# A change to a kernel

A Trainium2 kernel in raw Bass. Each change is traced through the code before it is run; then its result is given, and at the end why.

## The inputs

From the reference program:

~~~python
D_MODEL = 1024
BATCH = 1
SEQ = 512
DEPTH = 2
N_MIXERS = 2
MIX_WIDTH = D_MODEL
X_WIDTH = D_MODEL // 4
N_X_HEADS = 4
X_HEAD_DIM = X_WIDTH // N_X_HEADS
SEQ_MIX_WIDTH = MIX_WIDTH - X_WIDTH
LIN_HEAD_DIM = 128
N_LIN_HEADS = SEQ_MIX_WIDTH // LIN_HEAD_DIM
CONV_WIDTH = 4
CHUNK = 64
SB_HEAD_DIM = 64
N_SB_HEADS = SEQ_MIX_WIDTH // SB_HEAD_DIM
SB_BLOCK = 128
N_MEM = 256
D_FF = 4 * D_MODEL
EPS = 1e-6
N_A_LAYERS = (DEPTH + 1) // 2
N_B_LAYERS = DEPTH // 2
IN_A = 4 * SEQ_MIX_WIDTH + 2 * N_LIN_HEADS + X_WIDTH
IN_B = 3 * SEQ_MIX_WIDTH + X_WIDTH
DEPTH_2 = 1
HG_HEADS = 8
HG_DK = 128
HG_DV = D_MODEL // HG_HEADS
HG_KW = HG_HEADS * HG_DK
HG_VW = HG_HEADS * HG_DV
HG_CHUNK = 32
CONV_WIDTH_2 = D_MODEL
CONV_K = 31
IN_SIZES = (HG_KW, HG_KW, HG_VW, HG_VW, CONV_WIDTH_2, CONV_WIDTH_2, D_MODEL, D_MODEL)
IN_SPLITS = tuple(int(s) for s in np.cumsum(IN_SIZES)[:-1])
N_IN = sum(IN_SIZES)
PEER_HEADS = 8
PEER_NKEYS = 128
PEER_EXPERTS = PEER_NKEYS * PEER_NKEYS
def setup_inputs(seed=0):
    out = dict(first_inputs(seed))
    for name, value in second_inputs(seed + 1).items():
        if name != "x":
            out[name + "_2"] = value
    return out
def setup_inputs(seed=0):
    import zlib
    import numpy as np
    out = dict(_drawn_inputs(seed))
    spreads = {}
    factors = {'mem_norm': 3.521,
     'dt_bias_a': 8.0,
     'ada_b_2': 7.698,
     'norm1_g_2': 8.0,
     'lb_logits_2': 3.765,
     'hg_norm_g_2': 8.0,
     'conv_b_2': 64.0,
     'conv_ln_g_2': 64.0,
     'conv_ln_b_2': 64.0,
     'norm2_g_2': 40.023,
     'final_g_2': 7.812}
    for name, (base, spread) in spreads.items():
        noise = np.random.default_rng([zlib.crc32(name.encode()), seed]).standard_normal(out[name].shape)
        drawn = base * np.exp(spread * noise) if base else spread * noise
        out[name] = jnp.asarray(drawn.astype(out[name].dtype))
    for name, factor in factors.items():
        out[name] = (out[name] * factor).astype(out[name].dtype)
    return out
~~~

## The kernel

This version passes the check below. Parts that the changes do not touch are left out, as marked.

~~~python
from contextlib import ExitStack
import concourse.bass as bass
from concourse import mybir
F32 = mybir.dt.float32
F32R = mybir.dt.float32r
U32 = mybir.dt.uint32
ALU = mybir.AluOpType
ACT = mybir.ActivationFunctionType
AX_X = mybir.AxisListType.X
P = 128
SEQ = 512
D = 1024
DT = D // P
TT = SEQ // P
DEPTH = 2
XW = D // 4
XT = XW // P
# ... lines 18 to 21 left out
LH = MW // P
# ... lines 23 to 25 left out
NMEM = 256
# ... lines 27 to 32 left out
PH = 8
NKEY = 128
TOPK = 16
HP = 2 * PH
RING = 4
UNIT_K = 8
UNIT_N = 256
QUARTERS = 4
QT = FF // P // QUARTERS
HALVES = 4
GATHER = 16
class Tile:
    def __init__(self, sem, n, bank, use):
        self.sem, self.n, self.bank, self.use = sem, n, bank, use
class Unit:
    def __init__(self, u, src, cols):
        self.u, self.slot, self.load = u, u % RING, u // RING + 1
        self.src, self.cols = src, cols
def build(nc, a, out):
    ctx = ExitStack()
    with ctx:
        def sb(name, shape, dt=F32):
            return ctx.enter_context(nc.sbuf_tensor(name, shape, dt))
        def sem(name):
            return ctx.enter_context(nc.semaphore(name))
        ring = sb("weight_ring", [P, RING, UNIT_K * UNIT_N])
        X = sb("residual", [P, DT, SEQ])
        H = sb("normed", [P, DT, SEQ])
# ... lines 61 to 79 left out
        VT = (sum(n for _, n in VROWS) + P - 1) // P
        vec = sb("vector_columns", [P, VT * P])
        ada = sb("ada", [P, 6, DT])
        c_col = sb("silu_c", [P, DT])
# ... lines 84 to 86 left out
        memk = sb("mem_keys", [P, DEPTH, XT, NMEM])
# ... lines 88 to 91 left out
        psum = [ctx.enter_context(nc.psum_tensor(f"bank{i}", [P, 512], F32)) for i in range(8)]
        voff = {}
# ... lines 94 to 102 left out
        landed = [sem(f"weights_landed{i}") for i in range(RING)]
        half_done = sem("half_unit_done")
        psum_full = sem("psum_full")
        bank_out = [sem(f"bank_read{i}") for i in range(8)]
# ... lines 107 to 113 left out
        count = {"aux": 0, "unit": 0}
        uses = [0] * 8
        units = []
        def aux(bank):
            count["aux"] += 1
            uses[bank] += 1
            return Tile(psum_full, count["aux"], bank, uses[bank])
        def unit(src, cols=UNIT_N):
            u = Unit(len(units), src, cols)
            units.append(u)
            return u
        def half_tile(u, half, bank):
            uses[bank] += 1
            return Tile(half_done, 2 * u.u + half + 1, bank, uses[bank])
        def k_major(w):
            return w.rearrange("(k p) n -> p k n", p=P)
        def column_units(w, first, n):
            us = [unit(k_major(w)[:, :, first + UNIT_N * j:first + UNIT_N * (j + 1)]) for j in range(n)]
            return us, [half_tile(u, h, (2 * j + h) % 4) for j, u in enumerate(us) for h in range(2)]
# ... lines 133 to 135 left out
        norms = [aux(4)]
        kv_units, key_tiles, value_tiles = [], [], []
        for l in range(DEPTH):
            uk = unit(k_major(a["w_mem_kv"][l])[:, :, 0:XW])
            uv = unit(k_major(a["w_mem_kv"][l])[:, :, XW:2 * XW])
            kv_units.append((uk, uv))
# ... lines 142 to 149 stand in the diff
                c["turn"].append([aux(6), aux(7)])
                if x + 1 < XH:
                    c["sc"].append([aux(4), aux(5)])
# ... lines 153 to 169 left out
                    m["units"], m["up_tiles"], m["down_tiles"] = uu + du, ut, dt
# ... lines 171 to 180 left out
        memq_tiles = [[half_tile(uses_q, h, 2 + h) for h in range(2)]]
        l2_sums = [aux(4 + i % 4) for i in range(2 * LH)]
        tok_turn = aux(6)
        cross = [plan_cross()]
# ... lines 185 to 191 stand in the diff
                for j in range(GH):
                    if lv:
                        if lv < LEVELS - 1:
                            tx.append(aux(2 * j))
# ... lines 196 to 201 stand in the diff
                d["vturn"].append(aux(2 * j + 1))
            for j in range(GH):
# ... lines 204 to 224 left out
        mlps = [plan_mlp(0)]
# ... lines 226 to 273 left out
        hg[HH - 1]["kv"], hg[HH - 1]["o"] = aux(6), aux(7)
        zga_units, zga_tiles = column_units(w2, Z_GA, D // UNIT_N)
# ... lines 276 to 286 stand in the diff
            row_sums.append([aux(i) for i in range(2)])
            peer_back.append([aux(2 + i) for i in range(2)])
            if n + 2 < TT:
                peer_scores.append([aux(4 + i) for i in range(HP // 4)])
# ... lines 291 to 348 left out
        merged_f = hk_f
        mod_gain = sb("modulated_gain", [P, 2, DT])
        pq_f = region(0, HP)
        key_rows = arena[:, F2:F2 + HP * P].rearrange("p (i d) -> p i d", d=P)
        rows = arena[:, HP * SEQ:HP * SEQ + GATHER * D].rearrange("p (s d) -> p s d", d=D)
        keys_t, score_s, work_a, work_b = [ring[:, i, :] for i in range(4)]
        h_tok = Y[:, :, :].rearrange("p a n -> p (a n)").rearrange("p (t d) -> p t d", d=D)
        y_acc = H[:, :, :].rearrange("p a n -> p (a n)").rearrange("p (t d) -> p t d", d=D)
        tk = sqb[:, :, :].rearrange("p a n -> p (a n)")
        top_v = tk[:, 0:HP * TOPK].rearrange("p (i k) -> p i k", k=TOPK)
        top_i = tk[:, HP * TOPK:2 * HP * TOPK].bitcast(U32).rearrange("p (i k) -> p i k", k=TOPK)
        top_f = tk[:, 2 * HP * TOPK:3 * HP * TOPK].rearrange("p (i k) -> p i k", k=TOPK)
        NE = PH * TOPK
# ... lines 362 to 365 left out
        e_first, e_second = rs[:, 2 * NE:3 * NE], rs[:, 3 * NE:4 * NE]
        gates = [rs[:, (4 + i) * NE:(5 + i) * NE] for i in range(2)]
        experts = [rs[:, (6 + i) * NE:(7 + i) * NE].bitcast(U32) for i in range(2)]
        expert_w = sb("expert_weight", [P, NE])
# ... lines 370 to 376 stand in the diff
        gate_pass = sb("gate_pass", [P, 1])
        gate_sum = sb("gate_sum", [P, 2, PH])
# ... lines 379 to 411 left out
        ada_ready = sem("ada_ready")
# ... lines 413 to 431 left out
        id_ready = sem("expert_ids_ready")
        soft_in = sem("gate_logits_ready")
        soft_out = sem("gate_exp_ready")
        row_landed = [sem(f"row_landed{i}") for i in range(GATHER)]
        ids_copied = sem("row_ids_copied")
        pass_done = sem("slots_passed")
        row_free = sem("row_free")
        odd_free = sem("odd_row_free")
        diag_ready = sem("diagonals_ready")
        dots_taken = sem("dots_kept")
# ... lines 442 to 448 left out
        def full(eng, t):
            eng.wait_ge(t.sem, t.n)
        def have(eng, t):
            eng.wait_ge(bank_out[t.bank], t.use)
        def free(pe, t):
            if t.use > 1:
                pe.wait_ge(bank_out[t.bank], t.use - 1)
        pre_mlp = [2, 4]
        class Chain:
            def __init__(self, eng, s):
                self.eng, self.s, self.n = eng, s, 0
# ... lines 460 to 463 left out
            def link(self, ins):
                self.eng.wait_ge(self.s, self.mark(ins))
            def wait(self, n):
                self.eng.wait_ge(self.s, n)
# ... lines 468 to 475 left out
        def blk(ap, n):
            return ap[:, n * P:(n + 1) * P]
# ... lines 478 to 484 left out
        for name, _ in VROWS:
# ... lines 486 to 496 left out
        @block.sync
        def _(sp):
            sp.dma_start(x_rows, a["x"].rearrange("o (t p) d -> p (o t) d", p=P)).then_inc(s_x, 16)
            sp.dma_start(mem_rows, a["mem"].rearrange("o (t p) d -> p (o t) d", p=P)).then_inc(s_mem, 16)
            def load(u):
                if u.u >= RING:
                    sp.wait_ge(half_done, 2 * (u.u - RING + 1))
                sp.dma_start(ring[:, u.slot, 0:u.src.shape[1] * u.cols].rearrange("p (k n) -> p k n", n=u.cols),
                             u.src).then_inc(landed[u.slot], 16)
            def load_mlp(l):
                up, down = k_major(a["w_up"][l]), k_major(a["w_down"][l])
                with sp.Fori(0, QUARTERS) as i:
                    for j, u in enumerate(mlps[l]["units"]):
                        src = (up[:, :, bass.ds(i * (4 * UNIT_N) + j * UNIT_N, UNIT_N)] if j < 4 else
                               down[:, bass.ds(i * QT, QT), (j - 4) * UNIT_N:(j - 3) * UNIT_N])
                        sp.wait_ge(half_done, i * 16 + 2 * (u.u - RING + 1))
                        sp.dma_start(ring[:, u.slot, :].rearrange("p (k n) -> p k n", n=UNIT_N),
                                     src).then_inc(landed[u.slot], 16)
            for u in units[:mlps[0]["first"]]:
                load(u)
            load_mlp(0)
            for u in units[mlps[0]["first"] + 8 * QUARTERS:mlps[1]["first"]]:
                load(u)
            load_mlp(1)
            for u in units[mlps[1]["first"] + 8 * QUARTERS:]:
                load(u)
            for t in ya_tiles:
                have(sp, t)
            sp.dma_start(key_rows, a["peer_keys_2"].rearrange("o h s n d -> n (o h s) d")).then_inc(s_keys, 16)
            for n in range(TT):
                have(sp, out_turn[n][0])
                have(sp, out_turn[n][1])
                sp.dma_start(out[0, n * P:(n + 1) * P, :], h_tok[:, n, :]).then_inc(stored, 16)
            sp.wait_ge(stored, 16 * TT)
        @block.gpsimd
        def _(pool):
# ... lines 533 to 553 left out
            for g, d in enumerate(delta):
                for lv in range(LEVELS):
                    for j in range(GH):
                        if lv == 0:
                            have(pool, d["prep"][j][3])
                        else:
                            full(pool, d["X"][lv - 1][j])
                            if lv == 1:
                                pool.wait_ge(unit_ready, g * GH + j + 1)
# ... lines 563 to 580 left out
            for h in range(HH):
                for lv in range(LEVELS):
                    half = 1 << lv
# ... lines 584 to 590 left out
                    pool.tensor_tensor(dif[:, :, half:], b[:, :, half:], mid, ALU.subtract).then_inc(h_sub, 1)
# ... lines 592 to 596 left out
            phase = 0
            for n in range(TT):
                for table in (a["peer_u_2"][0], a["peer_v_2"][0]):
                    if phase % 2 == 0 and n:
                        pool.wait_ge(odd_free, PH + n * NE // 2)
                    with pool.Fori(0, PH // 2) as i:
                        pool.wait_ge(pass_done, i * 9 + (phase * 36 + 1))
                        pool.wait_ge(id_ready, i + (n * (PH // 2) + 1))
                        pool.tensor_tensor(gate_pass[:], zeros[:, 0:1], zeros[:, 0:1], ALU.add).then_inc(pass_done, 1)
# ... lines 606 to 624 left out
        def _(pe):
            nrm = [0]
            def norm_sum(t, width=SEQ, sq=None):
                i = nrm[0]
                nrm[0] += 1
                free(pe, t)
                for k in range(DT):
                    pe.wait_ge(sq_ready, DT * i + k + 1)
                    m = pe.matmul(psum[t.bank][:, 0:width], ones[:], sq[:, k, :] if sq is not None else
                                  sqb[:, k % 2, 0:width], start=k == 0, stop=k == DT - 1)
                    if k < DT - 1:
                        m.then_inc(sq_used, 1)
                    else:
                        m.then_inc(psum_full, 1)
            def block_of(u, k, c, n=P):
                return ring[:, u.slot, k * u.cols + c:k * u.cols + c + n]
            def project(us, tiles, rhs, width=SEQ, ready=None):
                for j, u in enumerate(us):
                    pe.wait_ge(landed[u.slot], 16 * u.load)
                    for h in range(2):
                        t = tiles[2 * j + h]
                        free(pe, t)
                        for k in range(DT):
                            if ready and j == 0 and h == 0:
                                ready(k)
                            m = pe.matmul(psum[t.bank][:, 0:width], block_of(u, k, h * P), rhs[:, k, :],
                                          start=k == 0, stop=k == DT - 1)
                        m.then_inc(half_done, 1)
            pre = [0]
            def normed(k):
                pe.wait_ge(norm_out, DT * pre[0] + k + 1)
            def turn(t, parts):
                free(pe, t)
                at = 0
                for src in parts:
                    r, c = src.shape
                    m = pe.transpose(psum[t.bank][0:c, at:at + r], src, ident[0:r, 0:r])
                    at += r
                m.then_inc(psum_full, 1)
            def cross_attention(l):
                c = cross[l]
                q, kk, vv = memq_of[l], memk[:, l], memv[:, l]
                def scores(x):
                    r = slice((x % 2) * XD, (x % 2) * XD + XD)
                    for b in range(2):
# ... lines 670 to 675 left out
                        m.then_inc(psum_full, 1)
# ... lines 677 to 679 left out
                for x in range(XH):
# ... lines 681 to 692 left out
                    m.then_inc(psum_full, 1)
            def head_sums(tiles, base):
                for i, t in enumerate(tiles):
                    free(pe, t)
                    pe.wait_ge(hs_ready, base + i + 1)
                    pe.matmul(psum[t.bank][:], ones[:], sqb[:, i % 2, :], start=True, stop=True).then_inc(psum_full, 1)
            def split_product(u, h, w, t, a_hi, a_lo, ready):
# ... lines 700 to 705 left out
                m.then_inc(half_done, 1)
            def mlp(l):
                m = mlps[l]
                with pe.Fori(0, QUARTERS) as i:
                    for j, u in enumerate(m["units"]):
                        up = j < 4
                        a_hi, a_lo = (in_hi, in_lo) if up else (hid_hi, hid_lo)
                        for h in range(2):
# ... lines 714 to 716 left out
                            def ready(k):
# ... lines 718 to 736 left out
            for l in range(DEPTH):
                uk, uv = kv_units[l]
                project([uk], key_tiles[l], mem_n, NMEM, normed if l == 0 else None)
                pe.wait_ge(landed[uv.slot], 16 * uv.load)
                for n in range(2):
                    t = value_tiles[l][n]
                    free(pe, t)
                    for k in range(DT):
                        m = pe.matmul(psum[t.bank][:, 0:XW], mem_n[:, k, n * P:(n + 1) * P], block_of(uv, k, 0, XW),
# ... lines 746 to 760 stand in the diff
            pe.wait_ge(landed[head_unit.slot], 16 * head_unit.load)
            for h, t in enumerate(head_tiles):
                free(pe, t)
# ... lines 764 to 766 left out
                m.then_inc(half_done, 1)
# ... lines 768 to 773 left out
            for g, d in enumerate(delta):
                heads = range(g * GH, (g + 1) * GH)
                for j, h in enumerate(heads):
                    gb, kk, qk, bb = d["prep"][j]
                    free(pe, gb)
                    pe.matmul(psum[gb.bank][:], ident[0:LH, h:h + 1].to_broadcast([LH, P]), gc6, start=True,
                              stop=True).then_inc(psum_full, 1)
                    if j == 0 and g == 0:
                        pe.wait_ge(hn_out, 2 * LH)
                    for t, rhs in ((kk, k_f), (qk, q_f)):
                        free(pe, t)
                        for n in range(TT):
                            m = pe.matmul(blk(psum[t.bank], n), blk(k_f[:, h, :], n), blk(rhs[:, h, :], n), start=True,
                                          stop=True)
                        m.then_inc(psum_full, 1)
# ... lines 789 to 794 stand in the diff
                        free(pe, t)
                        pe.wait_ge(lvl_ready, (g * LEVELS + lv) * GH + j + 1)
                        for n in range(TT):
# ... lines 798 to 803 stand in the diff
                        t = d["UX"][lv][j]
                        if lv == 1:
                            pe.wait_ge(unit_ready, g * GH + j + 1)
                        free(pe, t)
                        have(pe, d["X"][lv][j])
                        if lv < LEVELS - 1:
# ... lines 810 to 812 left out
                            m.then_inc(psum_full, 1)
                        for n in range(TT):
                            m = pe.matmul(blk(psum[t.bank], n), blk(X_t[j], n), blk(U_t[j], n), start=True, stop=True)
                        m.then_inc(psum_full, 1)
# ... lines 817 to 819 left out
                for j, h in enumerate(heads):
# ... lines 821 to 826 left out
                    m.then_inc(psum_full, 1)
# ... lines 828 to 832 left out
                    m.then_inc(psum_full, 1)
# ... lines 834 to 836 left out
            for n, st in enumerate(scan):
                for g in range(2):
                    if n:
# ... lines 840 to 845 left out
                        m.then_inc(psum_full, 1)
                for g in range(2):
# ... lines 848 to 857 left out
                    m.then_inc(psum_full, 1)
                    if n < TT - 1:
# ... lines 860 to 865 left out
                        m.then_inc(psum_full, 1)
            head_sums(o_sums, 2 * LH)
            def mixed(l):
                def ready(k):
# ... lines 870 to 907 left out
            for h in range(SH):
# ... lines 909 to 925 left out
                m.then_inc(psum_full, 1)
# ... lines 927 to 940 left out
            m.then_inc(psum_full, 1)
            norm_sum(ln_var)
            project(yb_units, yb_tiles, Y, ready=lambda k: pe.wait_ge(ln_out, k + 1))
            def hgrn_kv(h):
# ... lines 945 to 950 left out
                m.then_inc(psum_full, 1)
            def hgrn_out(h):
# ... lines 953 to 962 left out
                m.then_inc(psum_full, 1)
# ... lines 964 to 966 left out
            for h in range(HH):
                u, t = zg_units[h // 2], zg_tiles[h]
                pe.wait_ge(landed[u.slot], 16 * u.load)
# ... lines 970 to 972 left out
                m.then_inc(half_done, 1)
# ... lines 974 to 977 left out
                m.then_inc(psum_full, 1)
                if h:
                    hgrn_kv(h - 1)
                for lv in range(LEVELS):
# ... lines 982 to 987 left out
                    m.then_inc(psum_full, 1)
# ... lines 989 to 995 left out
            project(zga_units, zga_tiles, H)
            pre[0] += 1
# ... lines 998 to 1023 stand in the diff
                    free(pe, t)
                    pe.matmul(psum[t.bank][:], zeros[:], level_mask[:, 0:TT, :].rearrange("p l c -> p (l c)"), start=True, stop=False)
                with pe.Fori(0, PH) as i:
                    for k in range(1, TOPK, 2):
                        if k == 1:
                            pe.wait_ge(diag_ready, i + (n * PH + 1))
                        pe.wait_ge(row_landed[k], i * 16 + 16 * ((2 * n + 1) * PH + 1))
# ... lines 1031 to 1034 left out
                for t, c in zip(row_sums[n], (0, 512)):
                    pe.matmul(psum[t.bank][:], ident[:], y_acc[:, 0, c:c + 512], start=False, stop=False)
                    pe.matmul(psum[t.bank][:], ident[:], y_acc[:, 1, c:c + 512], start=False, stop=True).then_inc(psum_full, 1)
                for i in range(2):
# ... lines 1039 to 1045 stand in the diff
                    for j in range(4):
                        if n == 0:
                            normed(4 * i + j)
                    turn(out_turn[n][i], [blk(H[:, 4 * i + j, :], n) for j in range(4)])
        @block.scalar
        def _(act):
            ch = Chain(act, act_chain)
            for dst, src in row_parts:
                act.dma_start(dst, src).then_inc(s_vec, 16)
# ... lines 1055 to 1059 left out
            def norm_scale(t, src, ready, width=SEQ, scale=1.0 / D, sq=None):
                i = nrm[0]
                nrm[0] += 1
                for k in range(DT):
                    ready(act, k)
                    if k >= 2 and sq is None:
                        act.wait_ge(sq_used, (DT - 1) * i + k - 1)
                    act.activation(sqb[:, k % 2, 0:width] if sq is None else sq[:, k, :], src[:, k, :],
                                   ACT.Square).then_inc(sq_ready, 1)
                full(act, t)
                act.activation(rstd[:, 0, 0:width], psum[t.bank][:, 0:width], ACT.Ln, bias=eps[:, 0:1],
                               scale=scale).then_inc(bank_out[t.bank], 1)
                have(act, t)
                act.activation(rstd[:, 0, 0:width], rstd[:, 0, 0:width], ACT.Exp, scale=-0.5).then_inc(rstd_ready, 1)
            def head_scale(tiles, base, src, scale, ready=None, tail=None):
# ... lines 1075 to 1083 left out
                for i in range(len(tiles)):
                    if ready:
                        ready(i)
                    act.activation(sqb[:, i % 2, :], src[:, i, :], ACT.Square).then_inc(hs_ready, 1)
# ... lines 1088 to 1090 left out
            def take(t, dst, func=ACT.Copy, width=SEQ, rows=slice(0, P)):
                full(act, t)
                act.activation(dst, psum[t.bank][rows, 0:width], func).then_inc(bank_out[t.bank], 1)
# ... lines 1094 to 1106 left out
            def branch_out(tiles, t):
                def ready(eng, k):
# ... lines 1109 to 1111 left out
            def mlp(l):
                m = mlps[l]
                for k in range(DT):
                    act.wait_ge(norm_out, DT * pre_mlp[l] + k + 1)
                    act.activation(in_hi[:, k, :], H[:, k, :], ACT.Copy).then_inc(in_high, 1)
# ... lines 1117 to 1268 left out
            norm_scale(ln_var, Y, lambda eng, k: eng.wait_ge(centered, k + 1))
# ... lines 1270 to 1299 left out
            act.activation(Y[:, :, :], Y[:, :, :], ACT.Silu).then_inc(gate2_ready, 1)
            for k, t in enumerate(zga_tiles):
# ... lines 1302 to 1322 stand in the diff
                    act.wait_ge(act_in, n)
                    act.activation(expert_w[:], expert_w[:], ACT.Gelu).then_inc(act_out, 1)
                    for i, t in enumerate(row_sums[n - 1]):
                        take(t, y_sum[:, 512 * i:512 * (i + 1)])
            log_exp_table()
            norm_scale(norms[5], X, lambda eng, k: eng.wait_ge(x_ready, 4 * DT + 1))
# ... lines 1329 to 1331 left out
        def _(dve):
# ... lines 1333 to 1335 left out
            def take(t, dst, width=SEQ, rows=slice(0, P)):
                full(dve, t)
                dve.tensor_copy(dst, psum[t.bank][rows, 0:width]).then_inc(bank_out[t.bank], 1)
# ... lines 1339 to 1344 left out
            def add_branch(gain):
# ... lines 1346 to 1348 left out
                for k in range(DT + 1):
# ... lines 1350 to 1352 left out
                    if k:
                        ch.wait(marks[k - 1])
                        dve.tensor_tensor(X[:, k - 1, :], X[:, k - 1, :], Y[:, k - 1, :], ALU.add).then_inc(x_ready, 1)
            def mlp(l):
                m = mlps[l]
                for k in range(DT):
                    dve.wait_ge(in_high, DT * l + k + 1)
                    dve.tensor_tensor(in_lo[:, k, :], H[:, k, :], f32(in_hi[:, k, :]), ALU.subtract).then_inc(in_split, 1)
                ch.link(dve.memset(Y[:, :, :], 0.0))
                if l == 0:
                    dve.sem_inc(up_ready, 2)
                with dve.Fori(0, QUARTERS) as i:
# ... lines 1365 to 1370 left out
                    for k, t in enumerate(m["down_tiles"]):
                        dve.wait_ge(t.sem, i * 16 + t.n)
                        dve.tensor_tensor(Y[:, k, :], Y[:, k, :], psum[t.bank][:], ALU.add).then_inc(bank_out[t.bank], 1)
# ... lines 1374 to 1391 left out
            for k in range(DT):
                take(x_turn[k], X[:, k, :])
            for j, t in enumerate(vec_turn):
                r = min(P, VN - j * P)
                take(t, vec[:, j * P:j * P + r], width=r)
# ... lines 1397 to 1405 stand in the diff
            for i, t in enumerate(qkv_tiles):
                have(dve, t)
                src = conv_pad[:, i % 4, :]
                ch.link(dve.tensor_scalar(qkv[i], src[:, 0:SEQ], vcol("conv_w_a", i), None, ALU.mult))
# ... lines 1410 to 1425 left out
            src, dst = gtmp[1], gtmp[2]
            for lv in range(LEVELS):
# ... lines 1428 to 1437 left out
                src, dst = dst, (gtmp[3] if dst is gtmp[2] else gtmp[2])
# ... lines 1439 to 1449 left out
            for g, d in enumerate(delta):
# ... lines 1451 to 1474 left out
                for j in range(GH):
                    dve.wait_ge(lvl_ready, (g * LEVELS) * GH + j + 1)
# ... lines 1477 to 1480 left out
                for lv in range(1, LEVELS):
                    for j in range(GH):
                        if lv < LEVELS - 1:
                            t = d["TX"][lv][j]
                            full(dve, d["UX"][lv][j])
                            dve.tensor_tensor(T_t[j], T_t[j], psum[t.bank][:], ALU.subtract).then_inc(bank_out[t.bank], 1)
# ... lines 1487 to 1492 stand in the diff
                    dve.tensor_tensor(chunks(B_t[j]), chunks(psum[t.bank]), bc_last(bg_tok[:, :, h], P), ALU.mult)
                    dve.tensor_tensor(chunks(kdec_f[:, h, :]), chunks(psum[t.bank]), bc_last(kdec_tok[:, h, :], P),
# ... lines 1495 to 1521 left out
            for h in range(LH):
# ... lines 1523 to 1526 left out
                dve.tensor_tensor(H[:, h, :], q_f[:, h, :], gate_f[:, h, :], ALU.mult).then_inc(mix_ready, 1)
# ... lines 1528 to 1533 left out
            def softplus(h):
                for j, t in enumerate(stick[h]["z"]):
# ... lines 1536 to 1539 left out
                    dve.scalar_tensor_tensor(dst, psum[t.bank][:, j * P:], 0.0, stick_tmp[:, j, j * P:], ALU.max,
                                             ALU.add).then_inc(bank_out[t.bank], 1)
# ... lines 1542 to 1562 left out
            dve.tensor_tensor(lb[:, 0, :], vec[:, l0:l0 + DT], lb[:, 0, :], ALU.subtract).then_inc(lb_exp, 1)
# ... lines 1564 to 1625 left out
            src, dst = b4, f4
            for lv in range(LEVELS + 1):
                h = 1 << lv
                if lv == LEVELS:
                    dve.tensor_copy(dst, src).then_inc(cum_ready, 1)
# ... lines 1631 to 1633 left out
                src, dst = dst, src
# ... lines 1635 to 1652 left out
            for h in range(HH):
# ... lines 1654 to 1661 left out
                def pairs(lv):
                    half = 1 << lv
# ... lines 1664 to 1672 left out
                    dve.tensor_tensor(v[0][:, :, half:], v[3][:, :, half:], v[1][:, :, half:], ALU.mult).then_inc(h_pairs, 1)
# ... lines 1674 to 1695 left out
            for k, t in enumerate(ya_tiles):
# ... lines 1697 to 1700 left out
                dve.tensor_tensor(merged_f[:, k, :], merged_f[:, k, :], yb_f[:, k, :], ALU.add).then_inc(merged, 1)
            for k, t in enumerate(wo_tiles):
                full(dve, t)
# ... lines 1704 to 1710 stand in the diff
            sums = work_b[:, 0:SG * TOPK * TOPK]
            def best16(groups, val, idx, src, left):
                for lo in (0, 8):
                    cur = src if lo == 0 else left
                    for i in range(groups):
                        ch.mark(dve.max(val[:, i, lo:lo + 8], cur[:, i, :]))
                    m = ch.n
# ... lines 1718 to 1723 left out
            def search(n, g):
                halves = slice(2 * SG * g, 2 * SG * (g + 1))
                heads = slice(SG * g, SG * (g + 1))
                es = slice(SG * g * TOPK, SG * (g + 1) * TOPK)
                ne = SG * TOPK
                best16(2 * SG, top_v[:, halves, :], top_i[:, halves, :], s3[:, halves, :], left_keys)
                ch.link(dve.tensor_copy(top_f[:, halves, :], top_i[:, halves, :]))
                pair = top_v[:, halves, :].rearrange("p (h s) k -> p h s k", s=2)
                grid = [P, SG, TOPK, TOPK]
                ch.link(dve.tensor_tensor(sums.rearrange("p (h x y) -> p h x y", x=TOPK, y=TOPK),
                                          pair[:, :, 0, :].unsqueeze(3).to_broadcast(grid),
                                          pair[:, :, 1, :].unsqueeze(2).to_broadcast(grid), ALU.add))
                best16(SG, best[:, heads, :], pos_u[:, heads, :], sums.rearrange("p (h c) -> p h c", c=TOPK * TOPK), left_sums)
                pos2 = pos_u[:, heads, :].rearrange("p h k -> p (h k)")
                ids = top_f[:, halves, :].rearrange("p (h s) k -> p h s k", s=2)
                hit = sums.rearrange("p (e x) -> p e x", x=TOPK)
                hit4 = sums.rearrange("p (h k x) -> p h k x", k=TOPK, x=TOPK)
                for side, dst in ((0, e_first), (1, e_second)):
                    ch.link(dve.tensor_scalar(part_u[:, es], pos2, 4 if side == 0 else 15, None,
                                              ALU.logical_shift_right if side == 0 else ALU.bitwise_and))
                    ch.link(dve.tensor_copy(part_f[:, es], part_u[:, es]))
                    ch.link(dve.tensor_tensor(hit, bc_mid(iota16[:], ne), bc_last(part_f[:, es], TOPK), ALU.is_equal))
                    ch.link(dve.tensor_tensor(hit4, hit4, ids[:, :, side, :].unsqueeze(2).to_broadcast(grid), ALU.mult))
                    ch.link(dve.tensor_reduce(dst[:, es], hit, AX_X, ALU.add))
                ch.link(dve.scalar_tensor_tensor(e_first[:, es], e_first[:, es], float(NKEY), e_second[:, es], ALU.mult,
                                                 ALU.add))
# ... lines 1750 to 1772 stand in the diff
                ch.link(dve.tensor_reduce(gate_sum[:, 0, :], g3, AX_X, ALU.add))
                ch.link(dve.reciprocal(gate_sum[:, 1, :], gate_sum[:, 0, :]))
# ... lines 1775 to 1781 left out
                phase = 2 * n + 1
                for g in range(PH // SG):
                    with dve.Fori(0, SG) as i:
                        at = GATHER + phase * NE + g * SG * TOPK
                        dve.wait_ge(row_free, i * TOPK + at)
                        dve.tensor_scalar(row_w[:], expert_w[:, bass.ds(i * TOPK + g * SG * TOPK, TOPK)], 1.0, None,
                                          ALU.mult).then_inc(w_copied, 1)
                        dve.wait_ge(w_copied, i + (n * PH + g * SG + 1))
                        dve.wait_ge(odd_free, i * (TOPK // 2) + (PH + (n * PH + g * SG) * TOPK // 2))
# ... lines 1791 to 1793 left out
                        for k in range(0, TOPK, 2):
                            dve.wait_ge(row_free, i * TOPK + (at + k - 2))
                            dve.wait_ge(row_landed[k], i * 16 + 16 * (phase * PH + g * SG + 1))
                            part = y_acc[:, k // 2 % 2, :]
                            dve.scalar_tensor_tensor(part, rows[:, k, :], row_w[:, k:k + 1], part, ALU.mult, ALU.add).then_inc(
# ... lines 1799 to 1804 left out
                dve.wait_ge(row_free, GATHER + (phase + 1) * NE)
                dve.sem_inc(y_ready, 1)
# ... lines 1807 to 1815 left out
            dve.sem_inc(x_ready, 1)
# ... lines 1817 to 1836 left out
~~~

## The check

Each version is built for the chip and then run in the instruction-level simulator with its race detector on. The run must end, and the outputs must be finite and agree with the reference within bounds. A version can fail by a data race, a semaphore race, a deadlock, NaN or inf, wrong values, a read of memory that it has not written, or a refusal by the build. The simulator fills memory that was never written with NaN and refuses most reads of bytes that still belong to an earlier tile.

## Change 1, to the kernel above

~~~diff
--- before.py
+++ after.py
@@ -142,8 +142,6 @@
             key_tiles.append([half_tile(uk, h, h) for h in range(2)])
             value_tiles.append([half_tile(uv, h, 2 + h) for h in range(2)])
         ADA_N = 6 * D // P
-        ada_units = [unit(k_major(a["ada_w_2"][0])[:, :, UNIT_N * j:UNIT_N * (j + 1)]) for j in range(ADA_N // 2)]
-        ada_tile = half_tile(ada_units[-1], 1, 5)
         def plan_cross():
             c = {"sc": [[aux(4), aux(5)]], "turn": [], "out": []}
             for x in range(XH):
@@ -185,7 +183,7 @@
         GH = 3
         delta = []
         for g in range(LH // GH):
-            d = {"prep": [[aux(4 * (j % 2) + b) for b in range(4)] for j in range(GH)], "X": [], "TX": [], "UX": []}
+            d = {"prep": [[aux(4 * (j % 2) + b) for b in range(4)] for j in range(GH)], "X": [], "TX": [], "UX": [], "ada": []}
             for lv in range(LEVELS):
                 d["X"].append([aux(2 * j) for j in range(GH)])
                 tx, ux = [], []
@@ -196,6 +194,10 @@
                         ux.append(aux(2 * j + 1))
                 d["TX"].append(tx)
                 d["UX"].append(ux)
+                per = ADA_N // 2 // (LH // GH)
+                d["ada"].append([unit(k_major(a["ada_w_2"][0])[:, :, UNIT_N * j:UNIT_N * (j + 1)])
+                                 for j in range(g * per + 2 * lv, g * per + min(2 * lv + 2, per))])
+            d["ada_tile"] = half_tile([u for us in d["ada"] for u in us][-1], 1, 7)
             d["kturn"], d["vturn"], d["u"], d["w"] = [], [], [], []
             for j in range(GH):
                 d["kturn"].append(aux(2 * j))
@@ -276,11 +278,19 @@
         hg_sums = [aux(4 + h % 4) for h in range(HH)]
         ya_units, ya_tiles = column_units(a["w_a_2"][0], 0, D // UNIT_N)
         wo_units, wo_tiles = column_units(a["w_out_2"][0], 0, D // UNIT_N)
+        key_turn = [aux(4 + i) for i in range(HP // 4)]
         norms.append(aux(4))
-        pq_units, pq_tiles = column_units(a["peer_wq_2"][0], 0, HP * P // UNIT_N)
-        key_turn = [aux(4 + i) for i in range(HP // 4)]
-        tok_turns = [[aux(2 * (n % 2) + i) for i in range(2)] for n in range(TT)]
-        peer_scores = [[aux(4 + i) for i in range(HP // 4)] for n in range(2)]
+        SG = 2
+        pq_units, pq_tiles, tok_turns, peer_scores = [], [], [], [[]]
+        wq = k_major(a["peer_wq_2"][0])
+        for g in range(PH // SG):
+            for j in range(SG * g, SG * (g + 1)):
+                pq_units.append(unit(wq[:, :, UNIT_N * j:UNIT_N * (j + 1)]))
+                pq_tiles += [half_tile(pq_units[-1], h, (2 * j + h) % 4) for h in range(2)]
+            if g == 0:
+                tok_turns = [[aux(2 * (n % 2) + i) for i in range(2)] for n in range(TT)]
+            peer_scores[0].append(aux(4 + g))
+        peer_scores.append([aux(4 + i) for i in range(HP // 4)])
         peer_back = []
         row_sums = []
         for n in range(TT):
@@ -370,7 +380,7 @@
         iota16 = sb("iota16", [P, TOPK])
         iota_i = sb("iota16_int", [P, TOPK], mybir.dt.int32)
         row_ids = sb("row_ids", [P, 2, TOPK], U32)
-        dots = sb("dots", [P, 2, TOPK])
+        dots = sb("dots", [P, TOPK])
         row_w = sb("row_weights", [P, TOPK])
         y_sum = y_acc[:, 2, :]
         diag = y_acc[:, 3, :].rearrange("p (k c) -> p k c", c=P)
@@ -746,15 +756,6 @@
                                       start=k == 0, stop=k == DT - 1)
                     m.then_inc(half_done, 1)
             pre[0] += 1
-            pe.wait_ge(ada_ready, 1)
-            free(pe, ada_tile)
-            for j, u in enumerate(ada_units):
-                pe.wait_ge(landed[u.slot], 16 * u.load)
-                for h in range(2):
-                    for k in range(DT):
-                        m = pe.matmul(psum[ada_tile.bank][:, 2 * j + h:2 * j + h + 1], block_of(u, k, h * P),
-                                      c_col[:, k:k + 1], start=k == 0, stop=k == DT - 1)
-                    m.then_inc(half_done, 1)
             norm_sum(norms[1])
             project(qkv_units, qkv_tiles, H, ready=normed)
             project(gate_units, gate_tiles, H)
@@ -789,6 +790,19 @@
                     free(pe, bb)
                     pe.matmul(psum[bb.bank][:], ident[0:LH, h:h + 1].to_broadcast([LH, P]), beta6, start=True,
                               stop=True).then_inc(psum_full, 1)
+                def modulation(lv):
+                    t = d["ada_tile"]
+                    if lv == 0:
+                        pe.wait_ge(ada_ready, 1)
+                        free(pe, t)
+                    for i, u in enumerate(d["ada"][lv]):
+                        pe.wait_ge(landed[u.slot], 16 * u.load)
+                        for h in range(2):
+                            c = 2 * (2 * lv + i) + h
+                            for k in range(DT):
+                                m = pe.matmul(psum[t.bank][:, c:c + 1], block_of(u, k, h * P), c_col[:, k:k + 1],
+                                              start=k == 0, stop=k == DT - 1)
+                            m.then_inc(half_done, 1)
                 for lv in range(LEVELS):
                     for j in range(GH):
                         t = d["X"][lv][j]
@@ -798,6 +812,7 @@
                             m = pe.matmul(blk(psum[t.bank], n), blk(B_t[j], n), blk(T_t[j], n) if lv else ident[:],
                                           start=True, stop=True)
                         m.then_inc(psum_full, 1)
+                    modulation(lv)
                     if not lv:
                         continue
                     for j in range(GH):
@@ -998,26 +1013,31 @@
             head_sums(hg_sums, 3 * LH)
             project(ya_units, ya_tiles, hq_f, ready=lambda k: pe.wait_ge(mix_ready, LH + k + 1))
             project(wo_units, wo_tiles, merged_f, ready=lambda k: pe.wait_ge(merged, k + 1))
-            norm_sum(norms[4])
-            project(pq_units, pq_tiles, H, ready=normed)
-            pre[0] += 1
             pe.wait_ge(s_keys, 16)
             for i, t in enumerate(key_turn):
                 turn(t, [key_rows[:, 4 * i + j, :] for j in range(4)])
-            for n in range(TT):
-                for i in range(2):
-                    turn(tok_turns[n][i], [blk(H[:, 4 * i + j, :], n) for j in range(4)])
-            for t in key_turn + pq_tiles:
+            norm_sum(norms[4])
+            def key_scores(n, i):
+                t = peer_scores[n][i]
+                free(pe, t)
+                for x in pq_tiles[4 * i:4 * i + 4]:
+                    have(pe, x)
+                for j in range(4):
+                    m = pe.matmul(blk(psum[t.bank], j), blk(pq_f[:, 4 * i + j, :], n), blk(keys_t, 4 * i + j), start=True,
+                                  stop=True)
+                m.then_inc(psum_full, 1)
+            for t in key_turn:
                 have(pe, t)
-            def key_scores(n):
-                for i, t in enumerate(peer_scores[n]):
-                    free(pe, t)
-                    for j in range(4):
-                        m = pe.matmul(blk(psum[t.bank], j), blk(pq_f[:, 4 * i + j, :], n), blk(keys_t, 4 * i + j), start=True,
-                                      stop=True)
-                    m.then_inc(psum_full, 1)
-            for n in range(2):
-                key_scores(n)
+            for g in range(PH // SG):
+                project(pq_units[SG * g:SG * (g + 1)], pq_tiles[2 * SG * g:2 * SG * (g + 1)], H, ready=normed if g == 0 else None)
+                if g == 0:
+                    for n in range(TT):
+                        for i in range(2):
+                            turn(tok_turns[n][i], [blk(H[:, 4 * i + j, :], n) for j in range(4)])
+                key_scores(0, g)
+            pre[0] += 1
+            for i in range(HP // 4):
+                key_scores(1, i)
             pe.sem_inc(odd_free, PH)
             for n in range(TT):
                 for t in row_sums[n]:
@@ -1039,7 +1059,8 @@
                     have(pe, row_sums[n][i])
                     turn(peer_back[n][i], [y_sum[:, (4 * i + j) * P:(4 * i + j + 1) * P] for j in range(4)])
                 if n + 2 < TT:
-                    key_scores(n + 2)
+                    for i in range(HP // 4):
+                        key_scores(n + 2, i)
             norm_sum(norms[5])
             for n in range(TT):
                 for i in range(2):
@@ -1302,21 +1323,23 @@
                 take(t, zga_f[:, k, :], ACT.Sigmoid)
             log_exp_table()
             head_scale(hg_sums, 3 * LH, hq_f, 1.0 / P, lambda i: have(act, hg[i]["o"]))
-            norm_scale(norms[4], X, lambda eng, k: have(eng, wo_tiles[k]))
-            for i, t in enumerate(pq_tiles):
-                take(t, pq_f[:, i, :])
             for i, t in enumerate(key_turn):
                 take(t, keys_t[:, 512 * i:512 * (i + 1)])
-            for n in range(TT):
-                for i in range(2):
-                    take(tok_turns[n][i], h_tok[:, n, 512 * i:512 * (i + 1)])
+            norm_scale(norms[4], X, lambda eng, k: have(eng, wo_tiles[k]))
+            for g in range(PH // SG):
+                for i in range(2 * SG * g, 2 * SG * (g + 1)):
+                    take(pq_tiles[i], pq_f[:, i, :])
+                if g == 0:
+                    for n in range(TT):
+                        for i in range(2):
+                            take(tok_turns[n][i], h_tok[:, n, 512 * i:512 * (i + 1)])
+                take(peer_scores[0][g], score_s[:, 512 * g:512 * (g + 1)])
             for n in range(TT + 1):
                 if n:
                     act.wait_ge(soft_in, 4 * n)
                     act.activation(gates[(n - 1) % 2], gates[(n - 1) % 2], ACT.Exp).then_inc(soft_out, 1)
-                if n < TT:
-                    if n:
-                        act.wait_ge(id_ready, 4 * n)
+                if 0 < n < TT:
+                    act.wait_ge(id_ready, 4 * n)
                     for i, t in enumerate(peer_scores[n]):
                         take(t, score_s[:, 512 * i:512 * (i + 1)])
                 if n:
@@ -1397,9 +1420,6 @@
             for k in range(DT):
                 take(mem_turn[k], mem_f[:, k, :], width=NMEM)
             normalize(mem_f, mem_n, lambda k: vcol("mem_norm", k), NMEM)
-            full(dve, ada_tile)
-            dve.tensor_tensor(ada[:].rearrange("p a k -> p (a k)"), psum[ada_tile.bank][:, 0:ADA_N],
-                              vec[:, voff["ada_b_2"]:voff["ada_b_2"] + ADA_N], ALU.add).then_inc(bank_out[ada_tile.bank], 1)
             dve.memset(conv_pad[:, :, 0:CONV_A - 1], 0.0)
             normalize(X, H, lambda k: vcol("norm_pre_mix", k))
             qkv = [q_f[:, i, :] for i in range(LH)] + [k_f[:, i, :] for i in range(LH)] + [v_f[:, i, :] for i in range(LH)]
@@ -1487,6 +1507,12 @@
                         t = d["UX"][lv][j]
                         full(dve, t)
                         dve.tensor_tensor(U_t[j], U_t[j], psum[t.bank][:], ALU.subtract).then_inc(bank_out[t.bank], 1)
+                t = d["ada_tile"]
+                full(dve, t)
+                per = ADA_N // (LH // GH)
+                b0 = voff["ada_b_2"] + g * per
+                dve.tensor_tensor(ada[:].rearrange("p a k -> p (a k)")[:, g * per:(g + 1) * per], psum[t.bank][:, 0:per],
+                                  vec[:, b0:b0 + per], ALU.add).then_inc(bank_out[t.bank], 1)
                 for j, h in enumerate(heads):
                     t = d["kturn"][j]
                     full(dve, t)
@@ -1704,7 +1730,6 @@
                 dve.scalar_tensor_tensor(X[:, k, :], psum[t.bank][:], ada[:, 2, k:k + 1], X[:, k, :], ALU.mult,
                                          ALU.add).then_inc(bank_out[t.bank], 1)
             modulate(1)
-            SG = 2
             s3 = score_s.rearrange("p (i c) -> p i c", c=P)
             left_keys = work_a[:, 0:2 * SG * P].rearrange("p (i c) -> p i c", c=P)
             left_sums = work_a[:, 0:SG * TOPK * TOPK].rearrange("p (h c) -> p h c", c=TOPK * TOPK)
@@ -1750,23 +1775,33 @@
                 dve.tensor_copy(experts[n % 2][:, es], e_first[:, es]).then_inc(id_ready, 1)
                 dve.tensor_tensor(gates[n % 2][:, es].rearrange("p (h k) -> p h k", k=TOPK), best[:, heads, :],
                                   best[:, heads, 0:1].to_broadcast([P, SG, TOPK]), ALU.subtract).then_inc(soft_in, 1)
-            for t in tok_turns[0] + tok_turns[1] + tok_turns[2] + tok_turns[3] + peer_scores[0]:
+            for t in tok_turns[0] + tok_turns[1] + tok_turns[2] + tok_turns[3]:
                 have(dve, t)
             dve.sem_inc(row_free, GATHER)
-            for g in range(PH // SG):
-                search(0, g)
+            have(dve, peer_scores[0][0])
+            search(0, 0)
+            def row_dots(n, first, count):
+                phase = 2 * n
+                with dve.Fori(0, count) as i:
+                    dve.wait_ge(dots_taken, i + (n * PH + first + 1))
+                    for k in range(TOPK):
+                        dve.wait_ge(row_landed[k], i * 16 + 16 * (phase * PH + first + 1))
+                        dve.tensor_tensor_reduce(rows[:, k, :], rows[:, k, :], h_tok[:, n, :], 1.0, 0.0, ALU.mult, ALU.add,
+                                                 dots[:, k:k + 1]).then_inc(row_free, 1)
+                    dve.wait_ge(row_free, i * TOPK + (GATHER + phase * NE + (first + 1) * TOPK))
+                    dve.tensor_scalar(expert_w[:, bass.ds(i * TOPK + first * TOPK, TOPK)], dots[:], 1.0, None,
+                                      ALU.mult).then_inc(dots_taken, 1)
+            dve.sem_inc(dots_taken, 1)
             for n in range(TT):
-                phase = 2 * n
-                with dve.Fori(0, PH // 2) as i:
-                    for half in range(2):
-                        for k in range(TOPK):
-                            dve.wait_ge(row_landed[k], i * 32 + 16 * (phase * PH + half + 1))
-                            dve.tensor_tensor_reduce(rows[:, k, :], rows[:, k, :], h_tok[:, n, :], 1.0, 0.0, ALU.mult, ALU.add,
-                                                     dots[:, half, k:k + 1]).then_inc(row_free, 1)
-                        dve.wait_ge(row_free, i * (2 * TOPK) + (GATHER + phase * NE + (half + 1) * TOPK))
-                        dve.tensor_scalar(expert_w[:, bass.ds(i * (2 * TOPK) + half * TOPK, TOPK)], dots[:, half, :], 1.0, None,
-                                          ALU.mult).then_inc(dots_taken, 1)
-                dve.wait_ge(dots_taken, PH * (n + 1))
+                if n:
+                    row_dots(n, 0, PH)
+                else:
+                    for g in range(PH // SG):
+                        row_dots(n, SG * g, SG)
+                        if g + 1 < PH // SG:
+                            have(dve, peer_scores[0][g + 1])
+                            search(0, g + 1)
+                dve.wait_ge(dots_taken, PH * (n + 1) + 1)
                 dve.sem_inc(act_in, 1)
                 g3 = gates[n % 2].rearrange("p (h k) -> p h k", k=TOPK)
                 dve.wait_ge(soft_out, n + 1)
~~~

### Trace

1. Hunks, in order.
- Plan: `ada_units` and `ada_tile` (bank 5) leave. Each delta group gets `d["ada"]`, its units spread over the levels, and `d["ada_tile"]` on bank 7.
- Plan: `key_turn` (banks 4 to 7) moves before `norms.append(aux(4))`. The pq units and tiles come in four groups, with `tok_turns` after group 0 and `peer_scores[0][g]` after each group.
- `dots` shrinks to `[P, TOPK]`.
- PE: the early ada block goes and `modulation(lv)` appears in the level loop.
- PE: `pe.wait_ge(s_keys, 16)` and the key turns move above `norm_sum(norms[4])` and every pq projection. `key_scores(n, i)` runs per tile.
- ACT: the key takes into `keys_t` move before `norm_scale(norms[4], ...)`. The pq takes are grouped, each with one score take.
- DVE: the bias add is split per group. `SG` moves to the plan. Search and `row_dots` interleave for n = 0, and `dots_taken` gets an extra 1.

2. Do the spread ada units cover all 48 columns? `ADA_N` is 6*1024/128 = 48, so there are 24 units. With LH = 6 and GH = 3 there are two groups, and `per` is 12. Level 0 of group 0 takes units 0 and 1, level 5 takes 10 and 11, and level 6 would give an empty range. The definition of `LEVELS` is left out; six levels or more are needed. On PE, `c = 2 * (2 * lv + i) + h` gives 0 to 3 at level 0 and 20 to 23 at level 5. DVE reads `psum[t.bank][:, 0:per]` with its own `per` = 24 and writes ada columns 0:24, then 24:48. The column arithmetic agrees.

3. Is bank 7 clear while the levels run? Prep j = 1 uses banks 4 to 7. X and TX use 0, 2, 4 and UX uses 1, 3, 5. The tile is claimed after the level tiles, and `free(pe, t)` at level 0 waits for the previous reader of bank 7. Each column group opens with `start=k == 0` and finishes before the next opens. The Trainium skill's PSUM page says that such a start clears bits over the bank, not data, so finished columns keep their sums. DVE waits for `2*u+2` on `half_done` at the last unit of the group, which is the last matmul into the bank. No collision is visible here; the planned u and w tiles are left out.

4. Are ada units consumed in index order? The plan appends them g by g and lv by lv, and PE calls `modulation(lv)` in that order. Their total is still 24 before `mlps[0]`, so `first` and the slots of the MLP units do not move. Loads depend on `half_done` alone, which PE raises without needing a later load. Nothing waits in a ring there.

5. Does the order of `psum_full` counts match PE after the move? Plan: key_turn, norms[4], tok_turns, peer_scores[0][0..3], peer_scores[1]. PE: the key turns, `norm_sum(norms[4])`, project group 0, the tok turns, `key_scores(0, 0)`, then groups 1 to 3, then `key_scores(1, i)`. The counts agree.

6. Now the moved wait. PE, after `project(wo_units, ...)`, meets `pe.wait_ge(s_keys, 16)` and only later projects any pq unit. Who raises `s_keys`? The one printed increment is on the sync queue: `sp.dma_start(key_rows, a["peer_keys_2"]...).then_inc(s_keys, 16)`. Where does it stand? Behind `for u in units[mlps[1]["first"] + 8 * QUARTERS:]: load(u)` and behind the `ya_tiles` waits. That loop covers every unit to the end of the list, the pq units included. No hunk touches the sync block, since line offsets on both sides of it agree (370 to 380, then 746 to 756).

7. Run that loop at its end. There are HP*P/UNIT_N = 16*128/256 = 8 pq units; call the first one index b. `load(u)` has `sp.wait_ge(half_done, 2 * (u.u - RING + 1))` with RING = 4.
- b: waits 2*(b-3), met after unit b-4, the first wo unit. b+1, b+2 and b+3 wait for the other wo units, the last at 2*b. PE projects all four wo units before the `s_keys` wait, so these four loads are issued.
- b+4: waits 2*(b+1), that is, both halves of pq unit b.
- b+7: waits 2*(b+4).

PE stands at `s_keys` with `half_done` = 2*b. Unit b is projected only after the key turns and `norm_sum(norms[4])`. Sync stands at b+4 needing 2*b+2, and the key DMA is behind it on the same queue.

8. Can anything else break this cycle? `half_done` is raised only by PE in the printed lines, and all later increments come after the wait. The s_keys wait is an engine-queue wait, so PE cannot pass it. In the old order the pq projection came first, which let sync drain its loads and reach the key DMA; the move removed that. Only a second increment of `s_keys` in an unseen line would rescue it, and the passing code has no printed sign of one. The hang holds on every schedule.

9. Does a race come before it? `keys_t, score_s, work_a, work_b = [ring[:, i, :] for i in range(4)]` lays these buffers over the weight ring. ACT now takes key turns into slot 0, and later scores into slot 1, while pq weights still pass through those slots; DVE `search(0, 0)` writes slots 2 and 3 too. The DMA of a pq unit into slot 0 waits on `half_done`, while the ACT write waits on `psum_full`, so nothing orders the pair. That is a second fault, a data race. But ACT's key take needs `full(act, t)` for a key turn, and the key turn is behind `s_keys`. These accesses are never reached.

10. The rest of the diff. `dots_taken` starts with `dve.sem_inc(dots_taken, 1)`; for n = 0, first = 0, i = 0 the wait is 1, at first = 2 it is 3, the last head raises it to 9, and the end wait is 8*1 + 1 = 9. For n = 1 the first wait is 8+0+1 = 9 and for n = 3 the last is 24+7+1 = 32. These counts hold. The single `dots` tile is rewritten only after the copy is counted. `row_landed` waits `16 * (phase * PH + first + 1)` plus 16 per head, matching one load per slot and head. `search(0, 0)` needs only score tile 0, yet lies after the hang.

11. Weighing. The ada move and the new counts trace cleanly on the printed lines. Two faults remain: the ring overlap, which is possible only beyond the key turns, and the circular wait between PE at `s_keys` and sync at pq unit b+4, which is certain and met first. The forecast is a deadlock.

Verdict before the run: it deadlocks (chance of passing: 3 in 100).

### Result

The version deadlocked.

~~~text
DeadlockException: Deadlock detected!
simulate(): machine quiescent with 24 timeline(s) still parked — deadlock:
  core 0 I-10972: parked on SemWait { wait: SyncWait { sync_type: semaphore, id: 105, ant_name: Some("psum_full"), wait_mode: sem_ge_imm, wait_value: Some(481), wait_reg: None }, receive_overhead_ns: 8 }
  core 0 I-1122: parked on SemWait { wait: SyncWait { sync_type: semaphore, id: 174, ant_name: Some("expert_ids_ready"), wait_mode: sem_ge_reg, wait_value: None, wait_reg: Some("Pool_tmp_1119") }, receive_overhead_ns: 35 }
  core 0 I-13875: parked on SemWait { wait: SyncWait { sync_type: semaphore, id: 123, ant_name: Some("rstd_ready"), wait_mode: sem_ge_imm, wait_value: Some(12), wait_reg: None }, receive_overhead_ns: 7 }
[cut]
~~~

## Trying a fix

Steps 6 to 8 found this fault: the park on psum_full at 481 is likely ACT on key_turn[0], unraised while PE waits on s_keys. Step 9's ring overlap would follow a cure by reordering the DMA alone, so key turns and scores must follow every pq projection.

~~~diff
--- before.py
+++ after.py
@@ -279,8 +279,7 @@
         ya_units, ya_tiles = column_units(a["w_a_2"][0], 0, D // UNIT_N)
         wo_units, wo_tiles = column_units(a["w_out_2"][0], 0, D // UNIT_N)
-        key_turn = [aux(4 + i) for i in range(HP // 4)]
         norms.append(aux(4))
         SG = 2
-        pq_units, pq_tiles, tok_turns, peer_scores = [], [], [], [[]]
+        pq_units, pq_tiles, tok_turns = [], [], []
         wq = k_major(a["peer_wq_2"][0])
         for g in range(PH // SG):
@@ -290,6 +289,6 @@
             if g == 0:
                 tok_turns = [[aux(2 * (n % 2) + i) for i in range(2)] for n in range(TT)]
-            peer_scores[0].append(aux(4 + g))
-        peer_scores.append([aux(4 + i) for i in range(HP // 4)])
+        key_turn = [aux(4 + i) for i in range(HP // 4)]
+        peer_scores = [[aux(4 + i) for i in range(HP // 4)] for n in range(2)]
         peer_back = []
         row_sums = []
@@ -1014,7 +1013,4 @@
             project(ya_units, ya_tiles, hq_f, ready=lambda k: pe.wait_ge(mix_ready, LH + k + 1))
             project(wo_units, wo_tiles, merged_f, ready=lambda k: pe.wait_ge(merged, k + 1))
-            pe.wait_ge(s_keys, 16)
-            for i, t in enumerate(key_turn):
-                turn(t, [key_rows[:, 4 * i + j, :] for j in range(4)])
             norm_sum(norms[4])
             def key_scores(n, i):
@@ -1027,6 +1023,4 @@
                                   stop=True)
                 m.then_inc(psum_full, 1)
-            for t in key_turn:
-                have(pe, t)
             for g in range(PH // SG):
                 project(pq_units[SG * g:SG * (g + 1)], pq_tiles[2 * SG * g:2 * SG * (g + 1)], H, ready=normed if g == 0 else None)
@@ -1035,6 +1029,12 @@
                         for i in range(2):
                             turn(tok_turns[n][i], [blk(H[:, 4 * i + j, :], n) for j in range(4)])
-                key_scores(0, g)
             pre[0] += 1
+            pe.wait_ge(s_keys, 16)
+            for i, t in enumerate(key_turn):
+                turn(t, [key_rows[:, 4 * i + j, :] for j in range(4)])
+            for t in key_turn:
+                have(pe, t)
+            for i in range(HP // 4):
+                key_scores(0, i)
             for i in range(HP // 4):
                 key_scores(1, i)
@@ -1324,6 +1324,4 @@
             log_exp_table()
             head_scale(hg_sums, 3 * LH, hq_f, 1.0 / P, lambda i: have(act, hg[i]["o"]))
-            for i, t in enumerate(key_turn):
-                take(t, keys_t[:, 512 * i:512 * (i + 1)])
             norm_scale(norms[4], X, lambda eng, k: have(eng, wo_tiles[k]))
             for g in range(PH // SG):
@@ -1334,5 +1332,8 @@
                         for i in range(2):
                             take(tok_turns[n][i], h_tok[:, n, 512 * i:512 * (i + 1)])
-                take(peer_scores[0][g], score_s[:, 512 * g:512 * (g + 1)])
+            for i, t in enumerate(key_turn):
+                take(t, keys_t[:, 512 * i:512 * (i + 1)])
+            for i, t in enumerate(peer_scores[0]):
+                take(t, score_s[:, 512 * i:512 * (i + 1)])
             for n in range(TT + 1):
                 if n:
~~~

PE now consumes all eight pq units before s_keys, so sync reaches the key DMA. The key, score and search writes into the ring follow the last weight read. Plan, PE and ACT agree: norms[4], tok_turns, key_turn, then peer_scores. The ada spread, the grouped projections, and the search interleaved with row_dots stay. The remaining risk is a second fault in that interleaving or in lines left out; the printed counts close, so a pass is likely. Chance of passing: 84 in 100.

The patched version passed the check.

The run confirms that the hang is gone and that the patched version shows no other fault in the simulator; the patched version was not run on a chip. The patch cures both the cycle and the ring overlap. It gives up the n = 0 key scores and `search(0, 0)` starting between pq projections. "must follow every pq projection" holds only while the four buffers stay over the ring; otherwise sync could issue the key load before the pq loads. That `psum_full` 481 is ACT at `key_turn[0]` is a guess at left-out lines, and the printed part of the message does not show the parks of PE and sync; these follow from the code, and the pass bears them out. No run tested a hunk alone.

## Why change 1 failed

The rule comes from the code: each queue issues in order, so a wait blocks everything that follows it on its queue, the increments that another queue needs included.

Before the change PE projected all pq units ahead of the wait. Their `half_done` increments let sync drain its loads and reach the key DMA, and the same order kept the key, score and search buffers out of ring slots that still carried weights.

A chip would be expected to hang too, since the same semaphores block the same queues (not run).

The trace in hindsight. Steps 6 to 8 decided it, and they hold. The result settles the hang.

It leaves step 9's race untested, because the key takes were never reached. Step 9 is too broad where it says that nothing orders a pq load into slot 0 against the key takes. PE has `have(pe, t)` for every key turn before it projects pq unit b, and the loads of b+4 and later wait for the `half_done` increments of such projections. The later load into slot 0 would therefore come after the key takes and overwrite the keys, which gives wrong values; that load and the key takes are not a race. No such chain orders the first pq load into slot 0, or the score take into slot 1 against the later load there. The patched version lacks that overlap: key takes, score takes and `search(0, 0)` all come after the last pq projection, so its pass does not show what the race detector would have said.

Step 2 rested on the unseen `LEVELS`, step 3 left the u and w tiles open, and step 8 allowed for an unseen increment of `s_keys`. The deadlock is consistent with no such increment existing. The pass, with the ada hunks untouched, is consistent with `LEVELS` being at least six and with bank 7 being clear.

To carry over. When a wait is moved ahead of work on one queue, find the instruction that raises its semaphore and check whether anything before it on its own queue needs the work now placed behind the wait; for ring loads, run the last loads with RING in hand, and check which buffers share the ring's bytes.
